# A change to a kernel

A Trainium2 kernel in raw Bass. Each change is traced through the code before it is run; then its result is given, and at the end why.

## The inputs

From the reference program:

~~~python
D_MODEL = 1024
BATCH = 1
SEQ = 512
DEPTH = 2
D_FF = 2816
DN_ALPHA = (2.0 * DEPTH) ** 0.25
DN_BETA = (8.0 * DEPTH) ** -0.25
LN_EPS = 1e-5
N_MOD = 9
RG_WIDTH = D_MODEL
RG_BLOCKS = 16
RG_BLOCK = RG_WIDTH // RG_BLOCKS
CONV_W = 4
RG_C = 8.0
GLA_HEADS = 4
GLA_DK = (D_MODEL // 2) // GLA_HEADS
GLA_DV = D_MODEL // GLA_HEADS
GLA_RANK = 16
GLA_TAU = 16.0
GLA_CHUNK = 64
EVEN_SPLITS = (RG_WIDTH, RG_WIDTH, GLA_HEADS * GLA_DK, GLA_HEADS * GLA_DK,
               GLA_HEADS * GLA_DV, GLA_HEADS * GLA_DV, GLA_RANK)
EVEN_OFFSETS = tuple(int(o) for o in np.cumsum(EVEN_SPLITS)[:-1])
EVEN_IN = sum(EVEN_SPLITS)
EVEN_MIX = RG_WIDTH + GLA_HEADS * GLA_DV
MLA_HEADS = 8
MLA_NOPE = 128
MLA_ROPE = 64
MLA_V = 128
MLA_Q_RANK = 256
MLA_KV_RANK = 128
MLA_QBLOCK = 128
ROPE_THETA = 10000.0
ODD_IN = MLA_Q_RANK + MLA_KV_RANK + MLA_ROPE
N_EVEN = (DEPTH + 1) // 2
N_ODD = DEPTH // 2
F32 = jnp.float32
GRID_W = 64
CTX_LEN = 256
HEAD_DIM = 64
D_CONV = 512
CONV_K = 31
def setup_inputs(seed=0):
    out = dict(first_inputs(seed))
    for name, value in second_inputs(seed + 1).items():
        if name != "x":
            out[name + "_2"] = value
    return out
def setup_inputs(seed=0):
    import zlib
    import numpy as np
    out = dict(_drawn_inputs(seed))
    spreads = {}
    factors = {'mod_b': 5.251,
     'conv_b': 7.623,
     'rg_ba': 8.0,
     'rg_bx': 8.0,
     'gla_wa2': 3.562,
     'gla_ba': 8.0,
     'gla_norm_g': 8.0,
     'q_norm_g': 8.0,
     'kv_norm_g': 8.0,
     'ctx_2': 4.102,
     'norm_g_2': 8.0,
     'b_ada_2': 5.991,
     'conv_b_2': 8.0,
     'cln_g_2': 8.0,
     'cln_b_2': 8.0,
     'na_q_norm_2': 8.0,
     'na_k_norm_2': 8.0,
     'na_rpb_2': 8.0,
     'wa_q_norm_2': 8.0,
     'wa_k_norm_2': 8.0,
     'wa_sink_2': 8.0}
    for name, (base, spread) in spreads.items():
        noise = np.random.default_rng([zlib.crc32(name.encode()), seed]).standard_normal(out[name].shape)
        drawn = base * np.exp(spread * noise) if base else spread * noise
        out[name] = jnp.asarray(drawn.astype(out[name].dtype))
    for name, factor in factors.items():
        out[name] = (out[name] * factor).astype(out[name].dtype)
    return out
~~~

## The kernel

This version passes the check below. Parts that the changes do not touch are left out, as marked.

~~~python
from contextlib import ExitStack
import numpy as np
import concourse.bass as bass
from concourse import mybir
F32 = mybir.dt.float32
F32R = mybir.dt.float32r
I32 = mybir.dt.int32
ALU = mybir.AluOpType
ACT = mybir.ActivationFunctionType
D = 1024
S = 512
NT = 8
LN_EPS = 1e-5
EPS = 1e-6
ALPHA = 4.0 ** 0.25
# ... lines 16 to 22 stand in the diff
    ("conv2_w", 248), ("conv2_b", 8), ("cln_g", 8), ("cln_b", 8), ("na_q", 2), ("na_k", 2), ("wa_q", 2),
    ("wa_k", 2), ("sink", 16), ("freq", 1),
]
CONST = [("ones", 128), ("bones", 128), ("rax", 128), ("ident", 128), ("rmla", 128), ("cmask", 512),
         ("causal", 512), ("wmask", 384), ("cosx", 512), ("sinx", 512)]
def places(table):
    at, out = 0, {}
# ... lines 30 to 34 left out
CONST_AT, NCONST = places(CONST)
class Lin:
    def __init__(self, name, tensor, idx, mgs, kt, k0, mt, kch, split, low, toks):
        self.name, self.tensor, self.idx, self.mgs, self.kt, self.k0 = name, tensor, idx, list(mgs), kt, k0
# ... lines 39 to 42 left out
    def first(self, m):
        return self.slab0 + (m // self.mt) * len(self.cuts)
    def ahead(self, m):
        last, n = self.first(m) + len(self.cuts) - 1, self.first(m)
# ... lines 47 to 66 left out
        self.slot, self.before = None, None
# ... lines 68 to 98 left out
    for k0 in (0, 4):
# ... lines 100 to 198 left out
        self.nc, self.ctx, self.sems, self.count, self.at, self.newest = nc, ctx, {}, {}, {}, {}
# ... lines 200 to 204 left out
        assert key not in self.at, key
        self.count[name] += by
        self.at[key] = self.newest[name[0]] = (self.sems[name], self.count[name])
# ... lines 208 to 224 left out
def _build(nc, a, out, ctx):
    te, ve, se, ge, sy = nc.tensor, nc.vector, nc.scalar, nc.gpsimd, nc.sync
    ev = Events(nc, ctx)
    at, newest = ev.at, ev.newest
    def sig(*key):
        return ev.count_up(1, key)
    def dsig(*key):
        return ev.count_up(16, key)
    def prev(engine):
        return newest[engine]
    def close(engine, phase):
        at[(engine + "_end", phase)] = newest[engine]
    def sb(name, n, dt=F32):
        return ctx.enter_context(nc.sbuf_tensor(name, [128, n], dt))
    cols = sb("cols", NCOL)
    const = sb("const", NCONST)
    modc = sb("modc", 144)
# ... lines 242 to 248 stand in the diff
        base = o0 // 8 * 8
        key = (base, o1, dt == F32R)
        if key not in cuts:
            i = len(cuts)
            with ExitStack() as inner:
                if base:
                    inner.enter_context(nc.sbuf_tensor(f"before{i}", [128, base], F32))
                cuts[key] = inner.enter_context(nc.sbuf_tensor(f"cut{i}", [128, o1 - base], dt))
        return cuts[key][:, o0 - base:o1 - base]
    def ar(o0, o1):
        return cut(o0, o1, F32)
    def rr(o0, o1):
        return cut(o0, o1, F32R)
    PS = [ctx.enter_context(nc.psum_tensor(f"ps{i}", [128, 512], F32)) for i in range(8)]
    def col(name, i=0, n=1):
        return cols[:, COL_AT[name][0] + i:COL_AT[name][0] + i + n]
    def con(name, i=0, n=None):
        o, w = CONST_AT[name]
        return const[:, o + i:o + i + (w if n is None else n)]
    def region(off, nt, n):
        return ar(off, off + nt * n).rearrange("p (t n) -> p t n", n=n)
# ... lines 270 to 273 left out
    def epsc(v):
        return small[:, 0:1] if v == LN_EPS else small[:, 1:2]
    ones, ident, one_col = con("ones"), con("ident"), small[:, 2:3]
# ... lines 277 to 284 left out
    first = [ar(F0 + 2 * D * t, F0 + 2 * D * (t + 1)) for t in range(8)]
# ... lines 286 to 298 left out
    QT, KT, VT, LR = region(F0, 4, 512), region(F0 + 2048, 4, 512), region(F0 + 4096, 4, 1024), region(F0 + 8192, 4, 512)
# ... lines 300 to 307 left out
    CQ = region(F0, 4, 512)
    QN = region(F0 + 2048, NT, 512)
    QP = region(F0 + 6144, 4, 512)
    KN = region(F0 + 8192, NT, 512)
    VM = region(F0 + 12288, 4, 1024)
    posb = ar(F0 + 16384, F0 + 16896).bitcast(I32)
    UT = [ar(23040 + 512 * i, 23040 + 512 * (i + 1)) for i in range(16)]
# ... lines 315 to 322 left out
    AG = region(P0 + 4 * CPW, 4, 768)
    Y = region(P0, NT, 768)
    P1 = P0 + 6324
    NQ, NK, NV = region(P1, 4, 768), region(P1 + 3072, 4, 768), region(P1 + 6144, 6, 512)
# ... lines 327 to 341 stand in the diff
        return UH[:, k, g[0]:g[1]], UL[:, k, g[0]:g[1]]
# ... lines 343 to 380 left out
    def sp_linear(name):
        L = LIN[name]
# ... lines 383 to 412 left out
        for _ in range(n):
# ... lines 414 to 436 left out
    bank_until, turn, bank, kept = [None] * 8, [0], {}, set()
    def pe_take(until):
        while turn[0] % 8 in kept:
            turn[0] += 1
        b = turn[0] % 8
        turn[0] += 1
        if bank_until[b] is not None:
            te.wait_ge(*(yield bank_until[b]))
        bank_until[b] = until
        return b
    def pe_weights(n):
        te.wait_ge(*(yield low_of(n) if SLABS[n].lin.split else raw_of(n)))
    def pe_linear(name, x, groups, until, ready, after=None, beside=None):
        L = LIN[name]
# ... lines 451 to 477 left out
    def pe_linear_tok(name, x, until, ready, ncol=256, c0s=(0,)):
# ... lines 479 to 520 left out
    def nothing(m):
        return
        yield
    def pe_sum(parts, lhs, n, until, key):
        b = bank[key] = yield from pe_take(until)
        for i, (t, ready) in enumerate(parts):
# ... lines 527 to 544 left out
        for i, (v, key) in enumerate(((cb, "d_cb"), (cb2, "d_c2"), (cc, "d_cc"))):
# ... lines 546 to 561 left out
        se.activation(e, e, ACT.Exp, scale=-1.0).then_inc(*sig("a_lam", 1))
# ... lines 563 to 606 left out
        ve.scalar_tensor_tensor(out=q, in0=p, scalar=2.0, in1=q, op0=ALU.mult, op1=ALU.add).then_inc(*sig("v_lam", 7))
# ... lines 608 to 621 left out
        name, tile0, _ = [x for x in ffn_parts(l, f, half) if x[1] <= tile][-1]
# ... lines 623 to 809 left out
    def dve_ln(tag, h, m, last=4):
# ... lines 811 to 876 left out
        for k0 in (0, 4):
# ... lines 878 to 991 left out
        for k0 in (0, 4):
# ... lines 993 to 1023 left out
        for k0 in (0, 4):
# ... lines 1025 to 1171 left out
            ve.tensor_tensor_scan(bc, con("cmask"), LR[:, h, :], 0.0, ALU.mult, ALU.add).then_inc(*sig("v_bc", h))
# ... lines 1173 to 1245 left out
    def pe_rope(i, x, ready, n, r):
        b = bank["p_rp", i] = yield from pe_take(("v_rp0", i))
        te.wait_ge(*(yield ready))
# ... lines 1249 to 1260 left out
    def mla_jobs():
        out = []
        for h in range(8):
            r = slice(64 * (h % 2), 64 * (h % 2) + 64)
# ... lines 1265 to 1272 stand in the diff
        for name in ab("oi"):
            after = (lambda m: pe_ln(u, "B") if m == 0 else nothing(m)) if name[-1] == "A" else None
# ... lines 1275 to 1288 left out
    def act_odd():
# ... lines 1290 to 1305 left out
        for i in range(2):
            se.wait_ge(*(yield "p_cs", i))
            se.activation(TA[2 + i], PS[bank["p_cs", i]][:, :], ACT.Sqrt, bias=epsc(LN_EPS),
                          scale=D / (256, 128)[i]).then_inc(*sig("a_cstd", i))
# ... lines 1310 to 1370 left out
    def pool_odd():
# ... lines 1372 to 1374 left out
        for t in range(NT):
            ge.wait_ge(*(yield "a_oh", t))
            ge.tensor_tensor(UL[:, t, :], QN[:, t, :], UH[:, t, :].bitcast(F32), ALU.subtract).then_inc(*sig("g_ol", t))
        yield from pool_tail(("oo",), "o", (1, 2))
    def sp_odd():
        for name in ab("oi"):
            yield from sp_linear(name)
        sy.wait_ge(*(yield "v_x", "f10", 0))
# ... lines 1383 to 1418 stand in the diff
        for i in range(n + 3):
# ... lines 1420 to 1488 stand in the diff
    def act_ctx():
# ... lines 1490 to 1522 left out
    def act_mod(l, key, src, n, off, o):
# ... lines 1524 to 1527 left out
        for t in range(NT):
            se.wait_ge(*(yield "v_rn", key, t))
            se.activation(NH[:, t, off:off + n], t512[o + t % 2][:, 0:n], ACT.Identity, bias=adac[:, i + 24 * l + t:i + 24 * l + t + 1],
                          scale=ca[:, t:t + 1]).then_inc(*sig("a_nh", key, t))
# ... lines 1532 to 1536 left out
        ve.scalar_tensor_tensor(out=ca, in0=ad[:, 8:16], scalar=1.0, in1=col("norm_g", 8 * l, 8), op0=ALU.add,
                                op1=ALU.mult).then_inc(*sig("v_ca", key))
# ... lines 1539 to 1561 left out
    def nready(l, both):
        def ready(k, gi):
# ... lines 1564 to 1569 left out
    def pe_head_sums(key, groups, o):
        for gi, g in enumerate(groups):
            n = g[1] - g[0]
# ... lines 1573 to 1595 stand in the diff
            for gi, g in enumerate(groups):
                n = g[1] - g[0]
# ... lines 1598 to 1604 stand in the diff
                ve.wait_ge(*(yield "p_hb", key, t, gi))
                xt = x[:, t, g[0]:g[1]]
                ve.scalar_tensor_tensor(out=xt, in0=xt, scalar=gcol, in1=PS[bank["p_hb", key, t, gi]][:, 0:g[1] - g[0]],
# ... lines 1608 to 1611 left out
    def act_wk_norm(l, gi):
        n0, n1 = GR[gi]
        se.wait_ge(*(yield "p_hb", ("wq", l), 3, 0))
# ... lines 1615 to 1618 left out
        se.activation(t512[0][:, 0:n1 - n0], WK[:, 0, n0:n1], ACT.Square).then_inc(*sig("a_wsq", l, gi))
        se.wait_ge(*(yield "p_ws", l, gi))
        se.activation(t512[1][:, 0:n1 - n0], PS[bank["p_ws", l, gi]][:, 0:n1 - n0], ACT.Sqrt, bias=epsc(EPS),
                      scale=1.0 / 64).then_inc(*sig("a_wstd", l, gi))
# ... lines 1623 to 1628 left out
        ve.scalar_tensor_tensor(out=WK[:, 0, n0:n1], in0=WK[:, 0, n0:n1], scalar=gq[:, 3:4], in1=r, op0=ALU.mult,
                                op1=ALU.mult).then_inc(*sig("v_wn", l, gi))
# ... lines 1631 to 1640 left out
    def dve_taps(l, n, tiles_made=4):
        plan = taps_of(l)
        for _ in range(n):
            if taps_done[l] >= len(plan) or plan[taps_done[l]][0] >= tiles_made:
                return
            t, c0, w, h0, j0 = plan[taps_done[l]]
            taps_done[l] += 1
            o = AG[:, t, h0:h0 + w]
            for j in range(j0, min(j0 + 4, 31)):
                x, c = CP[:, t, c0 + j:c0 + j + w], col("conv2_w", 124 * l + 4 * j + t)
                if j == 0:
                    ve.wait_ge(*(yield "v_cp", l, t, 0))
                    ve.tensor_scalar(o, x, c, col("conv2_b", 4 * l + t), ALU.mult, ALU.add).then_inc(*sig("v_tap", l, t, h0, j))
                else:
                    ve.wait_ge(*prev("v"))
                    ve.scalar_tensor_tensor(out=o, in0=x, scalar=c, in1=o, op0=ALU.mult, op1=ALU.add).then_inc(*sig("v_tap", l, t, h0, j))
# ... lines 1657 to 1703 left out
    def dve_conv_norm(l):
        for c0, n, h0, g in spans(l):
# ... lines 1706 to 1710 left out
            ve.reciprocal(t512[2][:, 0:n], t512[2][:, 0:n]).then_inc(*sig("v_cr", l, h0))
            ve.wait_ge(*prev("v"))
            for t in range(4):
# ... lines 1714 to 1716 left out
                ve.tensor_tensor(o, o, t512[2][:, 0:n], ALU.mult).then_inc(*sig("v_cn2", l, h0, t))
    def act_branch(l, tag, groups, close_to):
        def epilogue(m):
            for gi, g in enumerate(groups):
# ... lines 1721 to 1725 left out
                se.activation(t512[i][:, 0:n], PS[bank[(tag, l), m, gi]][:, 0:n], ACT.Silu).then_inc(*sig("a_gate", tag, l, m, gi))
                se.wait_ge(*(yield "v_bp", tag, l, m, gi))
# ... lines 1728 to 1733 stand in the diff
                ve.wait_ge(*(yield "a_gate", tag, l, m, gi))
                tb = t512[i][:, 0:n]
# ... lines 1736 to 1777 left out
    def pool_merge(l, i, ms):
# ... lines 1779 to 1818 stand in the diff
            yield from pe_rms(key, 512 if key[0] == "x" else 256, 0 if key[0] == "x" else 5)
# ... lines 1820 to 1824 left out
            te.wait_ge(*(yield "d_sel",))
# ... lines 1826 to 1848 stand in the diff
        yield from pe_wk_norm(l, 1)
        yield from pe_merge(l, 1, [3], QG, ready)
        for t in range(4):
            yield from pe_rope((l, t), WQ[:, t, 0:512], ("v_hn", ("wq", l), t, 0), 512, con("rax"))
            yield from pe_merge(l, 1, [4 + t], QG, ready)
# ... lines 1854 to 1860 stand in the diff
        yield from pe_linear(("wo", l), nrhs, QG, lambda m, gi: ("v_out", l, m, gi), lambda k, gi: [(("v_yl", "g_yl2")[k % 2], l, k)])
    def act_second(l):
        QG, full = groups_of(l), l == 0
        nq = QG[-1][1]
        for key in sums_of(l):
            x = key[0] == "x"
            if l == 0:
                ready = lambda t: ("v_x", "f11", "B", t)
            else:
                ready = lambda t: ("v_out", 0, t, 0 if x else 1)
# ... lines 1871 to 1873 left out
        def glu(m):
            if m % 2:
                t = m // 2
                se.wait_ge(*(yield "p_mm", ("glu", l), m))
                for gi, (c0, n, h0, g) in enumerate(spans(l)):
                    if t >= 2:
                        se.wait_ge(*(yield "v_cp", l, t - 2, gi))
                    se.activation(t512[2 * gi + t % 2][:, 0:n], PS[bank[("glu", l), m, gi]][:, 0:n], ACT.Sigmoid).then_inc(*sig("a_glu", l, t, gi))
# ... lines 1882 to 1888 left out
        def tok(name, dst, ncol, d0, kind):
            yield from act_slabs(LIN[name].ahead(0))
            for t in range(6):
                se.wait_ge(*(yield "p_mm", name, t, 0))
                se.activation(dst[:, t, d0:d0 + ncol], PS[bank[name, t, 0]][:, 0:ncol], ACT.Copy).then_inc(*sig(*kind, t))
# ... lines 1894 to 1896 left out
        yield from act_linear(("nk", l), to(NK, ("nk", l), "a_nk", GR))
        se.wait_ge(*(yield "v_cp", l, 3, len(QG) - 1))
# ... lines 1899 to 1907 stand in the diff
            se.wait_ge(*(yield "v_b0", l, t))
            se.activation(BH[:, t, 0:nq], BF[t % 2][:, 0:nq], ACT.Copy).then_inc(*sig("a_bh0", l, t))
# ... lines 1910 to 1913 left out
        yield from act_linear(("wq", l), to(WQ, ("wq", l), "a_wq", QG))
# ... lines 1915 to 1921 stand in the diff
        yield from act_wk_norm(l, 0)
# ... lines 1923 to 1929 stand in the diff
        se.wait_ge(*(yield "p_end", ("merged", l)))
        for m in range(NT):
            se.wait_ge(*(yield "v_y", l, 2, m, len(QG) - 1))
            se.activation(NH[:, m, 0:nq], Y[:, m, 0:nq], ACT.Copy).then_inc(*sig("a_yh2", l, m))
        yield from act_linear(("wo", l), nothing)
    def dve_second(l):
        QG, full = groups_of(l), l == 0
# ... lines 1937 to 1939 left out
        for i, nme in enumerate(("na_q", "na_k", "wa_q", "wa_k")):
            ve.tensor_scalar(gq[:, i:i + 1], col(nme, l), 0.125 if i % 2 == 0 else 1.0, None, ALU.mult).then_inc(*sig("v_gq", l, i))
# ... lines 1942 to 1965 left out
        yield from dve_linear(("nk", l), taps(3))
# ... lines 1967 to 1978 stand in the diff
# ... lines 1979 to 1992 left out
# ... lines 1993 to 1999 stand in the diff
# ... lines 2000 to 2004 left out
        for t in range(4):
            yield from dve_rope((l, t), WQ[:, t, 0:512], 512, con("cosx"), con("sinx"), t512[2], t512[3])
# ... lines 2007 to 2013 stand in the diff
# ... lines 2014 to 2024 left out
        QG = groups_of(l)
# ... lines 2026 to 2046 left out
    def sp_second(l):
        for name in (("glu", l), ("nq", l), ("nk", l), ("nv", l, 0), ("nv", l, 1)):
# ... lines 2049 to 2058 stand in the diff
            yield from sp_linear(("proj", l, 0, m))
        for name in (("ngate", l), ("wq", l), ("wk", l), ("wv", l)):
# ... lines 2061 to 2154 left out
def _consts():
# ... lines 2156 to 2180 left out
    out["sinx"][:] = np.sin(ang)
# ... lines 2182 to 2191 stand in the diff
    j = np.arange(64)[:, None]
# ... lines 2193 to 2234 left out
    kv = g["w_kv_up"][0].reshape(128, 8, 256)
# ... lines 2236 to 2281 left out
    build(nc, aps, out)
# ... lines 2283 to 2289 stand in the diff
    out = nc.dram_tensor("out_x", (D, S), F32, kind="ExternalOutput").ap()
# ... lines 2291 to 2294 left out
~~~

## The check

Each version is built for the chip and then run in the instruction-level simulator with its race detector on. The run must end, and the outputs must be finite and agree with the reference within bounds. A version can fail by a data race, a semaphore race, a deadlock, NaN or inf, wrong values, a read of memory that it has not written, or a refusal by the build. The simulator fills memory that was never written with NaN and refuses most reads of bytes that still belong to an earlier tile.

## Change 1, to the kernel above

~~~diff
--- before.py
+++ after.py
@@ -16,7 +16,7 @@
 NEG = -1e30
 NRAW = 3
 MRING = 3
-ARENA = 49000
+ARENA = 52800
 COLS = [
     ("mod_b", 144), ("ln_g", 48), ("ln_b", 48), ("conv_w", 32), ("conv_b", 8), ("rg_ba", 8), ("rg_bx", 8),
     ("rg_lam", 8), ("gla_ba", 4), ("gla_g", 2), ("q_g", 2), ("kv_g", 1), ("norm_g", 16), ("b_ada", 48),
@@ -242,7 +242,7 @@
     adac = sb("adac", 96)
     deriv = sb("deriv", 144)
     small = sb("small", 4)
-    st = sb("st", 16)
+    st = sb("st", 32)
     cuts = {}
     def cut(o0, o1, dt):
         assert o1 <= ARENA, (o0, o1)
@@ -327,15 +327,16 @@
     BH, BL = rregion(P1 + 3072, 4, 768)
     SG = region(P1 + 6144, 4, 768)
     Z0 = P1 + 9216
-    WQ, WK, WV = region(P1, 4, 768), region(Z0 + 4096, 1, 768), region(Z0 + 4864, 6, 128)
-    SBUFS = [ar(Z0 + 768 * i, Z0 + 768 * (i + 1)) for i in range(3)]
-    PBUFS = [ar(Z0 + 768 * i, Z0 + 768 * (i + 1)) for i in range(3, 5)]
-    tt_sb = ar(Z0 + 3840, Z0 + 5632)
-    assert Z0 + 5632 <= ARENA
-    t512 = [ar(Z0 + 512 * i, Z0 + 512 * (i + 1)) for i in range(11)]
+    SBUFS = [region(Z0 + 1536 * i, 2, 768) for i in range(3)]
+    PBUFS = [region(Z0 + 1536 * i, 2, 768) for i in range(3, 5)]
+    Z1 = Z0 + 7680
+    tt_sb = [ar(Z1, Z1 + 1792), ar(13312, 13312 + 1792)]
+    assert Z1 + 1792 <= ARENA
+    WQ, WK, WV = region(P1, 4, 768), region(Z1, 1, 768), region(Z1 + 768, 6, 128)
+    t512 = [ar(Z0 + 512 * i, Z0 + 512 * (i + 1)) for i in range(15)]
     BF = [ar(Z0 + 768 * i, Z0 + 768 * (i + 1)) for i in range(2)]
-    sel = [const[:, CONST_AT["rmla"][0] + 8 * t:CONST_AT["rmla"][0] + 8 * t + 8] for t in range(4)]
-    back = [const[0:8, CONST_AT["cmask"][0] + 128 * t:CONST_AT["cmask"][0] + 128 * t + 128] for t in range(4)]
+    sel = const[:, CONST_AT["rmla"][0]:CONST_AT["rmla"][0] + 32]
+    back = [const[32 * t:32 * t + 32, CONST_AT["cmask"][0]:CONST_AT["cmask"][0] + 128] for t in range(4)]
     gq = deriv[:, 96:100]
     GR = [(0, 512), (512, 768)]
     def urhs(k, g):
@@ -1265,8 +1266,8 @@
             for qb in range(4):
                 w, q = (qb + 1) * 128, slice(qb * 128, qb * 128 + 128)
                 out.append(dict(
-                    init=-3e38, scale=192.0 ** -0.5, sink=None, bufs=(UT[8:12], UT[12:14]), rows=(0, 128), out=QN[:, h, q],
-                    scores=[(w, [(QN[:, h, q], KN[:, h, 0:w]), (QP[r, h // 2, q], CQ[r, 3, 0:w])], con("causal", 512 - w, w), None)],
+                    scale=192.0 ** -0.5, bufs=(UT[8:12], UT[12:14]), out=QN[:, h, q],
+                    scores=(w, [(QN[:, h, q], KN[:, h, 0:w]), (QP[r, h // 2, q], CQ[r, 3, 0:w])], con("causal", 512 - w, w)),
                     v=[VM[:, k, h * 128:(h + 1) * 128] for k in range(qb + 1)]))
         return out
     def pe_odd(u):
@@ -1383,36 +1384,30 @@
         sy.dma_start(posb, a["positions"].to_broadcast([128, S])).then_inc(*dsig("d_pos"))
         for name in [("qn",), ("qp",), ("kn",), ("vu",)] + ab("oo"):
             yield from sp_linear(name)
-    def chunks(J):
-        n = sum(w for w, _, _, _ in J["scores"]) // 128
-        return [(b0, min(n, b0 + 4)) for b0 in range(0, n, 4)]
     def pe_attention(tag, jobs):
         n = len(jobs)
         for i in range(n + 3):
             if i < n:
-                for gi, (w, pairs, _, _) in enumerate(jobs[i]["scores"]):
-                    b = bank["p_s", tag, i, gi] = yield from pe_take(("v_max", tag, i, gi))
-                    for k, (lh, rh) in enumerate(pairs):
-                        ins = te.matmul(PS[b][:, 0:w], lh, rh, start=k == 0, stop=k == len(pairs) - 1)
-                    ins.then_inc(*sig("p_s", tag, i, gi))
+                w, pairs, _ = jobs[i]["scores"]
+                b = bank["p_s", tag, i] = yield from pe_take(("v_max", tag, i))
+                for k, (lh, rh) in enumerate(pairs):
+                    ins = te.matmul(PS[b][:, 0:w], lh, rh, start=k == 0, stop=k == len(pairs) - 1)
+                ins.then_inc(*sig("p_s", tag, i))
             if 0 <= i - 2 < n:
                 J = jobs[i - 2]
                 sbuf = J["bufs"][0][(i - 2) % len(J["bufs"][0])]
                 te.wait_ge(*(yield "v_p", tag, i - 2))
-                for ci, (b0, b1) in enumerate(chunks(J)):
-                    b = bank["p_t", tag, i - 2, ci] = yield from pe_take((("a_pt", "v_pt")[ci], tag, i - 2))
-                    for k in range(b0, b1):
-                        ins = te.transpose(PS[b][:, (k - b0) * 128:(k - b0 + 1) * 128], sbuf[:, k * 128:(k + 1) * 128], ident)
-                    ins.then_inc(*sig("p_t", tag, i - 2, ci))
+                b = bank["p_t", tag, i - 2] = yield from pe_take(("a_pt", tag, i - 2))
+                for k in range(J["scores"][0] // 128):
+                    ins = te.transpose(PS[b][:, k * 128:(k + 1) * 128], sbuf[:, k * 128:(k + 1) * 128], ident)
+                ins.then_inc(*sig("p_t", tag, i - 2))
             if 0 <= i - 3 < n:
                 J = jobs[i - 3]
                 pbuf = J["bufs"][1][(i - 3) % len(J["bufs"][1])]
                 b = bank["p_pv", tag, i - 3] = yield from pe_take(("a_av", tag, i - 3))
-                for ci in range(len(chunks(J))):
-                    te.wait_ge(*(yield ("a_pt", "v_pt")[ci], tag, i - 3))
-                p0, p1 = J["rows"]
+                te.wait_ge(*(yield "a_pt", tag, i - 3))
                 for k, vk in enumerate(J["v"]):
-                    ins = te.matmul(PS[b][p0:p1, 0:128], vk, pbuf[:, k * 128:(k + 1) * 128], start=k == 0, stop=k == len(J["v"]) - 1)
+                    ins = te.matmul(PS[b][:, 0:128], vk, pbuf[:, k * 128:(k + 1) * 128], start=k == 0, stop=k == len(J["v"]) - 1)
                 ins.then_inc(*sig("p_pv", tag, i - 3))
     def act_attention(tag, jobs):
         n = len(jobs)
@@ -1420,69 +1415,153 @@
             if i < n:
                 J = jobs[i]
                 sbuf = J["bufs"][0][i % len(J["bufs"][0])]
-                at_, nm, sm, es = sum(x[0] for x in J["scores"]), *[st[:, 4 * (i % 4) + k:4 * (i % 4) + k + 1] for k in (1, 2, 3)]
+                w, nm, sm = J["scores"][0], *[st[:, 4 * (i % 4) + k:4 * (i % 4) + k + 1] for k in (1, 2)]
                 se.wait_ge(*(yield "v_nmax", tag, i))
-                se.activation(sbuf[:, 0:at_], sbuf[:, 0:at_], ACT.Exp, bias=nm, accum_out=sm).then_inc(*sig("a_exp", tag, i))
-                if J["sink"] is not None:
-                    se.activation(es, J["sink"], ACT.Exp, bias=nm).then_inc(*sig("a_sink", tag, i))
+                se.activation(sbuf[:, 0:w], sbuf[:, 0:w], ACT.Exp, bias=nm, accum_out=sm).then_inc(*sig("a_exp", tag, i))
             if 0 <= i - 2 < n:
                 J = jobs[i - 2]
-                pbuf = J["bufs"][1][(i - 2) % len(J["bufs"][1])]
-                b0, b1 = chunks(J)[0]
-                se.wait_ge(*(yield "p_t", tag, i - 2, 0))
+                pbuf, w = J["bufs"][1][(i - 2) % len(J["bufs"][1])], J["scores"][0]
+                se.wait_ge(*(yield "p_t", tag, i - 2))
                 if i - 2 >= len(J["bufs"][1]):
                     se.wait_ge(*(yield "p_pv", tag, i - 2 - len(J["bufs"][1])))
-                se.activation(pbuf[:, 0:b1 * 128], PS[bank["p_t", tag, i - 2, 0]][:, 0:b1 * 128], ACT.Copy).then_inc(*sig("a_pt", tag, i - 2))
+                se.activation(pbuf[:, 0:w], PS[bank["p_t", tag, i - 2]][:, 0:w], ACT.Copy).then_inc(*sig("a_pt", tag, i - 2))
             if 0 <= i - 3 < n:
-                J = jobs[i - 3]
-                p0, p1 = J["rows"]
                 se.wait_ge(*(yield "p_pv", tag, i - 3))
-                se.activation(J["out"], PS[bank["p_pv", tag, i - 3]][p0:p1, 0:128], ACT.Copy).then_inc(*sig("a_av", tag, i - 3))
-    def dve_attention(tag, jobs, between=lambda i: nothing(i)):
+                se.activation(jobs[i - 3]["out"], PS[bank["p_pv", tag, i - 3]][:, 0:128], ACT.Copy).then_inc(*sig("a_av", tag, i - 3))
+    def dve_attention(tag, jobs):
         n = len(jobs)
-        for i in range(n + 3):
+        for i in range(n + 2):
             if i < n:
                 J = jobs[i]
                 ns = len(J["bufs"][0])
                 sbuf = J["bufs"][0][i % ns]
                 mx, nm = [st[:, 4 * (i % 4) + k:4 * (i % 4) + k + 1] for k in (0, 1)]
                 if i >= ns:
-                    ve.wait_ge(*(yield "p_t", tag, i - ns, len(chunks(jobs[i - ns])) - 1))
-                first_, o = J["init"], 0
-                for gi, (w, _, mask, ready) in enumerate(J["scores"]):
-                    ve.wait_ge(*(yield "p_s", tag, i, gi))
-                    if ready is not None:
-                        ve.wait_ge(*(yield ready))
-                    if gi:
-                        ve.wait_ge(*prev("v"))
-                    ve.tensor_tensor_reduce(sbuf[:, o:o + w], PS[bank["p_s", tag, i, gi]][:, 0:w], mask, J["scale"], first_,
-                                            ALU.add, ALU.max, mx).then_inc(*sig("v_max", tag, i, gi))
-                    first_, o = mx, o + w
+                    ve.wait_ge(*(yield "p_t", tag, i - ns))
+                w, _, mask = J["scores"]
+                ve.wait_ge(*(yield "p_s", tag, i))
+                ve.tensor_tensor_reduce(sbuf[:, 0:w], PS[bank["p_s", tag, i]][:, 0:w], mask, J["scale"], -3e38,
+                                        ALU.add, ALU.max, mx).then_inc(*sig("v_max", tag, i))
                 ve.wait_ge(*prev("v"))
                 if i >= 4:
-                    ve.wait_ge(*(yield "a_exp" if jobs[i - 4]["sink"] is None else "a_sink", tag, i - 4))
+                    ve.wait_ge(*(yield "a_exp", tag, i - 4))
                 ve.tensor_scalar(nm, mx, -1.0, None, ALU.mult).then_inc(*sig("v_nmax", tag, i))
             if 0 <= i - 1 < n:
                 J = jobs[i - 1]
-                sbuf = J["bufs"][0][(i - 1) % len(J["bufs"][0])]
-                o, sm, es = sum(x[0] for x in J["scores"]), *[st[:, 4 * ((i - 1) % 4) + k:4 * ((i - 1) % 4) + k + 1] for k in (2, 3)]
-                if J["sink"] is not None:
-                    ve.wait_ge(*(yield "a_sink", tag, i - 1))
-                    ve.tensor_tensor(sm, sm, es, ALU.add).then_inc(*sig("v_sum", tag, i - 1))
+                sbuf, w = J["bufs"][0][(i - 1) % len(J["bufs"][0])], J["scores"][0]
+                sm = st[:, 4 * ((i - 1) % 4) + 2:4 * ((i - 1) % 4) + 3]
+                ve.wait_ge(*(yield "a_exp", tag, i - 1))
+                ve.reciprocal(sm, sm).then_inc(*sig("v_rsum", tag, i - 1))
+                ve.wait_ge(*prev("v"))
+                ve.tensor_scalar(sbuf[:, 0:w], sbuf[:, 0:w], sm, None, ALU.mult).then_inc(*sig("v_p", tag, i - 1))
+    def stat(i, k, s=None):
+        o = 8 * (i % 4) + 2 * k
+        return st[:, o:o + 2] if s is None else st[:, o + s:o + s + 1]
+    def pe_pairs(tag, jobs):
+        n = len(jobs)
+        for i in range(n + 3):
+            if i < n:
+                J, w = jobs[i], jobs[i]["w"]
+                for s in range(2 if w else 0):
+                    b = bank["p_s", tag, i, s] = yield from pe_take(("v_max", tag, i, s))
+                    te.matmul(PS[b][:, 0:w], J["q"][s], J["k"][s], start=True, stop=True).then_inc(*sig("p_s", tag, i, s))
+                b = bank["p_sx", tag, i] = yield from pe_take(("v_max", tag, i, 3))
+                for s in range(2):
+                    ins = te.matmul(PS[b][:, 256 * s:256 * s + 256], J["q"][s], J["kx"][s], start=True, stop=True)
+                ins.then_inc(*sig("p_sx", tag, i))
+            if 0 <= i - 2 < n:
+                w, sbuf = jobs[i - 2]["w"], SBUFS[(i - 2) % 3]
+                for s in range(2 if w else 0):
+                    te.wait_ge(*(yield "a_exp", tag, i - 2, s))
+                    b = bank["p_t", tag, i - 2, s] = yield from pe_take(("a_pt", tag, i - 2, s))
+                    for k in range(0, w, 128):
+                        ins = te.transpose(PS[b][:, k:k + 128], sbuf[:, s, k:k + 128], ident)
+                    ins.then_inc(*sig("p_t", tag, i - 2, s))
+                b = bank["p_tx", tag, i - 2] = yield from pe_take(("v_pt", tag, i - 2))
+                for s in range(2):
+                    te.wait_ge(*(yield "a_exp", tag, i - 2, s))
+                    for k in range(0, 256, 128):
+                        ins = te.transpose(PS[b][:, 256 * s + k:256 * s + k + 128], sbuf[:, s, w + k:w + k + 128], ident)
+                ins.then_inc(*sig("p_tx", tag, i - 2))
+            if 0 <= i - 3 < n:
+                J, w, pbuf = jobs[i - 3], jobs[i - 3]["w"], PBUFS[(i - 3) % 2]
+                b = bank["p_pv", tag, i - 3] = yield from pe_take(("v_o", tag, i - 3))
+                te.wait_ge(*(yield "v_rsum", tag, i - 3))
+                for s in range(2):
+                    te.matmul(PS[b][64 * s:64 * s + 64, 128:256], stat(i - 3, 2, s).to_broadcast([128, 64]), ident, start=True, stop=True)
+                for s in range(2 if w else 0):
+                    te.wait_ge(*(yield "a_pt", tag, i - 3, s))
+                te.wait_ge(*(yield "v_pt", tag, i - 3))
+                nv = len(J["v"][0])
+                for k in range(nv):
+                    for s in range(2):
+                        ins = te.matmul(PS[b][64 * s:64 * s + 64, 0:128], J["v"][s][k], pbuf[:, s, k * 128:(k + 1) * 128],
+                                        start=k == 0, stop=k == nv - 1)
+                ins.then_inc(*sig("p_pv", tag, i - 3))
+    def act_pairs(tag, jobs):
+        n = len(jobs)
+        for i in range(n + 3):
+            if i < n:
+                J, sbuf = jobs[i], SBUFS[i % 3]
+                se.wait_ge(*(yield "v_nmax", tag, i))
+                for s in range(2):
+                    x = sbuf[:, s, 0:J["w"] + 256]
+                    se.activation(x, x, ACT.Exp, bias=stat(i, 1, s), accum_out=stat(i, 2, s)).then_inc(*sig("a_exp", tag, i, s))
+                for s in range(2 if J["sink"] else 0):
+                    se.activation(stat(i, 3, s), J["sink"][s], ACT.Exp, bias=stat(i, 1, s)).then_inc(*sig("a_sink", tag, i, s))
+            if 0 <= i - 2 < n:
+                w, pbuf = jobs[i - 2]["w"], PBUFS[(i - 2) % 2]
+                for s in range(2 if w else 0):
+                    se.wait_ge(*(yield "p_t", tag, i - 2, s))
+                    if i >= 4:
+                        se.wait_ge(*(yield "p_pv", tag, i - 4))
+                    se.activation(pbuf[:, s, 0:w], PS[bank["p_t", tag, i - 2, s]][:, 0:w], ACT.Copy).then_inc(*sig("a_pt", tag, i - 2, s))
+            if 0 <= i - 3 < n:
+                se.wait_ge(*(yield "p_pv", tag, i - 3))
+                se.activation(jobs[i - 3]["out"], PS[bank["p_pv", tag, i - 3]][:, 0:128], ACT.Copy).then_inc(*sig("a_av", tag, i - 3))
+    def dve_pairs(tag, jobs, between=lambda i: nothing(i)):
+        n = len(jobs)
+        for i in range(n + 3):
+            if i < n:
+                J, w, sbuf = jobs[i], jobs[i]["w"], SBUFS[i % 3]
+                if i >= 3:
+                    ve.wait_ge(*(yield "p_tx", tag, i - 3))
+                for s in range(2 if w else 0):
+                    ve.wait_ge(*(yield "p_s", tag, i, s))
+                    if J["table"]:
+                        ve.wait_ge(*(yield J["table"][s]))
+                    ve.tensor_tensor_reduce(sbuf[:, s, 0:w], PS[bank["p_s", tag, i, s]][:, 0:w], J["mask"][s], 1.0, J["first"][s],
+                                            ALU.add, ALU.max, stat(i, 0, s)).then_inc(*sig("v_max", tag, i, s))
+                for s in range(2):
+                    ve.wait_ge(*(yield "p_sx", tag, i))
+                    if w:
+                        ve.wait_ge(*(yield "v_max", tag, i, s))
+                    ve.tensor_tensor_reduce(sbuf[:, s, w:w + 256], PS[bank["p_sx", tag, i]][:, 256 * s:256 * s + 256], con("causal", 0, 256),
+                                            1.0, stat(i, 0, s) if w else J["first"][s], ALU.add, ALU.max,
+                                            stat(i, 0, s)).then_inc(*sig("v_max", tag, i, 2 + s))
+                ve.wait_ge(*prev("v"))
+                if i >= 4:
+                    ve.wait_ge(*((yield "a_sink", tag, i - 4, 1) if jobs[i - 4]["sink"] else (yield "a_exp", tag, i - 4, 1)))
+                ve.tensor_scalar(stat(i, 1), stat(i, 0), -1.0, None, ALU.mult).then_inc(*sig("v_nmax", tag, i))
+            if 0 <= i - 1 < n:
+                sm = stat(i - 1, 2)
+                if jobs[i - 1]["sink"]:
+                    ve.wait_ge(*(yield "a_sink", tag, i - 1, 1))
+                    ve.tensor_tensor(sm, sm, stat(i - 1, 3), ALU.add).then_inc(*sig("v_sum", tag, i - 1))
                     ve.wait_ge(*prev("v"))
                 else:
-                    ve.wait_ge(*(yield "a_exp", tag, i - 1))
+                    ve.wait_ge(*(yield "a_exp", tag, i - 1, 1))
                 ve.reciprocal(sm, sm).then_inc(*sig("v_rsum", tag, i - 1))
-                ve.wait_ge(*prev("v"))
-                ve.tensor_scalar(sbuf[:, 0:o], sbuf[:, 0:o], sm, None, ALU.mult).then_inc(*sig("v_p", tag, i - 1))
-            if 0 <= i - 2 < n and len(chunks(jobs[i - 2])) > 1:
-                J = jobs[i - 2]
-                pbuf = J["bufs"][1][(i - 2) % len(J["bufs"][1])]
-                b0, b1 = chunks(J)[1]
-                ve.wait_ge(*(yield "p_t", tag, i - 2, 1))
-                if i - 2 >= len(J["bufs"][1]):
-                    ve.wait_ge(*(yield "p_pv", tag, i - 2 - len(J["bufs"][1])))
-                ve.tensor_copy(pbuf[:, b0 * 128:b1 * 128], PS[bank["p_t", tag, i - 2, 1]][:, 0:(b1 - b0) * 128]).then_inc(*sig("v_pt", tag, i - 2))
+            if 0 <= i - 2 < n:
+                w, pbuf = jobs[i - 2]["w"], PBUFS[(i - 2) % 2]
+                ve.wait_ge(*(yield "p_tx", tag, i - 2))
+                if i >= 4:
+                    ve.wait_ge(*(yield "p_pv", tag, i - 4))
+                ve.tensor_copy(pbuf[:, :, w:w + 256], PS[bank["p_tx", tag, i - 2]][:, :].rearrange("p (a n) -> p a n", a=2)).then_inc(*sig("v_pt", tag, i - 2))
+            if 0 <= i - 3 < n:
+                o = jobs[i - 3]["out"]
+                ve.wait_ge(*(yield "a_av", tag, i - 3))
+                ve.tensor_tensor(o, o, PS[bank["p_pv", tag, i - 3]][:, 128:256], ALU.mult).then_inc(*sig("v_o", tag, i - 3))
             yield from between(i)
     def pe_ctx():
         yield from pe_rms(("cx", 0), 256, 5)
@@ -1573,23 +1652,21 @@
             b = bank["p_hs", key, gi] = yield from pe_take(("a_hstd", key, gi))
             for t in range(4):
                 te.wait_ge(*(yield "a_hsq", key, gi, t))
-                te.matmul(PS[b][0:8, 0:n], sel[t], t512[o + t % 2][:, 0:n], start=t == 0, stop=t == 3).then_inc(*sig("p_hs", key, gi, t))
+                te.matmul(PS[b][32 * t:32 * t + 32, 0:n], sel, t512[o + t][:, 0:n], start=True, stop=True).then_inc(*sig("p_hs", key, gi, t))
     def act_head_sums(key, x, groups, o):
         for gi, g in enumerate(groups):
             n = g[1] - g[0]
             for t in range(4):
-                if t >= 2:
-                    se.wait_ge(*(yield "p_hs", key, gi, t - 2))
-                elif gi:
-                    se.wait_ge(*(yield "p_hs", key, gi - 1, 3))
-                se.activation(t512[o + t % 2][:, 0:n], x[:, t, g[0]:g[1]], ACT.Square).then_inc(*sig("a_hsq", key, gi, t))
+                if gi:
+                    se.wait_ge(*(yield "p_hs", key, gi - 1, t))
+                se.activation(t512[o + t][:, 0:n], x[:, t, g[0]:g[1]], ACT.Square).then_inc(*sig("a_hsq", key, gi, t))
             se.wait_ge(*(yield "p_hs", key, gi, 3))
-            se.activation(t512[o + 2 + gi][0:8, 0:n], PS[bank["p_hs", key, gi]][0:8, 0:n], ACT.Sqrt, bias=epsc(EPS)[0:8],
+            se.activation(t512[o + 4 + gi][:, 0:n], PS[bank["p_hs", key, gi]][:, 0:n], ACT.Sqrt, bias=epsc(EPS),
                           scale=1.0 / 64).then_inc(*sig("a_hstd", key, gi))
     def dve_head_sums(key, groups, o):
         for gi, g in enumerate(groups):
             ve.wait_ge(*(yield "a_hstd", key, gi))
-            r = t512[o + 2 + gi][0:8, 0:g[1] - g[0]]
+            r = t512[o + 4 + gi][:, 0:g[1] - g[0]]
             ve.reciprocal(r, r).then_inc(*sig("v_hr", key, gi))
     def pe_head_scale(key, groups, o):
         for t in range(4):
@@ -1598,7 +1675,7 @@
                 b = bank["p_hb", key, t, gi] = yield from pe_take(("v_hn", key, t, gi))
                 if t == 0:
                     te.wait_ge(*(yield "v_hr", key, gi))
-                te.matmul(PS[b][:, 0:n], back[t], t512[o + 2 + gi][0:8, 0:n], start=True, stop=True).then_inc(*sig("p_hb", key, t, gi))
+                te.matmul(PS[b][:, 0:n], back[t], t512[o + 4 + gi][32 * t:32 * t + 32, 0:n], start=True, stop=True).then_inc(*sig("p_hb", key, t, gi))
     def dve_head_scale(key, x, groups, gcol):
         for t in range(4):
             for gi, g in enumerate(groups):
@@ -1728,6 +1805,7 @@
                 se.activation(BH[:, m, g[0]:g[1]], t512[i][:, 0:n], ACT.Copy).then_inc(*sig("a_bh", tag, l, m, gi))
         yield from act_linear((tag, l), epilogue)
     def dve_branch(l, tag, src, groups):
+        ve.wait_ge(*prev("v"))
         def epilogue(m):
             for gi, g in enumerate(groups):
                 n, i = g[1] - g[0], 2 * gi + m % 2
@@ -1779,40 +1857,37 @@
         for m in ms:
             yield from pool_linear(("merge", l, i, m), nothing)
             yield from pool_linear(("proj", l, i, m), nothing)
-    def ctx_scores(q, k):
-        return (256, [(q, k)], con("causal", 0, 256), None)
+    HEADS = (slice(0, 64), slice(64, 128))
+    def table_at(l, t):
+        return tt_sb[t % 2 if l else 0]
     def na_jobs(l):
         out = []
-        for h in range(8):
-            r = slice(64 * (h % 2), 64 * (h % 2) + 64)
-            vh = [NV[:, k, h * 64:(h + 1) * 64] for k in range(6)]
-            kc = NK[r, h // 2, 512:768]
+        for t in range(4):
+            vh = [[NV[:, k, (2 * t + s) * 64:(2 * t + s + 1) * 64] for k in range(6)] for s in range(2)]
             for qb in range(6 if l == 0 else 4):
-                q = NQ[r, h // 2, qb * 128:(qb + 1) * 128]
-                a0 = 896 * (h % 2) + (6 - 2 * qb) * 64
-                window = [(512, [(q, NK[r, h // 2, 0:512])], tt_sb[:, a0:a0 + 512], (f"d_tt{h % 2}", l, h))]
-                out.append(dict(init=-3e38, scale=1.0, sink=None, bufs=(SBUFS, PBUFS), rows=(r.start, r.stop), out=q,
-                                scores=(window if qb < 4 else []) + [ctx_scores(q, kc)], v=vh if qb < 4 else vh[4:6]))
+                q = slice(qb * 128, (qb + 1) * 128)
+                a0 = (6 - 2 * qb) * 64
+                out.append(dict(w=512 if qb < 4 else 0, q=[NQ[r, t, q] for r in HEADS], k=[NK[r, t, 0:512] for r in HEADS],
+                                kx=[NK[r, t, 512:768] for r in HEADS], first=(-3e38, -3e38), sink=None,
+                                mask=[table_at(l, t)[:, 896 * s + a0:896 * s + a0 + 512] for s in range(2)] if qb < 4 else None,
+                                table=[(f"d_tt{s}", l, t) for s in range(2)] if qb == 0 else None,
+                                v=vh if qb < 4 else [x[4:6] for x in vh], out=NQ[:, t, q]))
         return out
     def wa_jobs(l):
         out = []
-        for i in range(8):
-            h, kv = (i // 2) + 4 * (i % 2), i % 2
-            r = slice(64 * kv, 64 * kv + 64)
-            sk, kc = col("sink", 8 * l + h), WK[r, 0, 512:768]
-            vh = [WV[:, k, kv * 64:(kv + 1) * 64] for k in range(6)]
+        for t in range(4):
+            sk = [col("sink", 8 * l + t + 4 * s) for s in range(2)]
+            vh = [[WV[:, k, s * 64:(s + 1) * 64] for k in range(6)] for s in range(2)]
             for qb in range(6 if l == 0 else 4):
-                q = WQ[r, i // 2, qb * 128:(qb + 1) * 128]
-                k0, k1 = max(0, qb - 1), min(4, qb + 2)
-                m0, w = 128 * (k0 - qb + 1), (k1 - k0) * 128
-                window = [(w, [(q, WK[r, 0, k0 * 128:k1 * 128])], con("wmask", m0, w), None)] if qb < 4 else []
-                out.append(dict(init=sk, scale=1.0, sink=sk, bufs=(SBUFS, PBUFS), rows=(r.start, r.stop), out=q,
-                                scores=window + [ctx_scores(q, kc)], v=(vh[k0:k1] if qb < 4 else []) + vh[4:6]))
+                q = slice(qb * 128, (qb + 1) * 128)
+                k0, k1 = (max(0, qb - 1), min(4, qb + 2)) if qb < 4 else (0, 0)
+                w, m0 = (k1 - k0) * 128, 128 * (k0 - qb + 1)
+                out.append(dict(w=w, q=[WQ[r, t, q] for r in HEADS], k=[WK[r, 0, k0 * 128:k1 * 128] for r in HEADS],
+                                kx=[WK[r, 0, 512:768] for r in HEADS], first=sk, sink=sk, mask=[con("wmask", m0, w)] * 2 if w else None,
+                                table=None, v=[x[k0:k1] + x[4:6] for x in vh], out=WQ[:, t, q]))
         return out
     def groups_of(l):
         return GR if l == 0 else GR[:1]
-    def nax(l):
-        return (6 if l == 0 else 4) * 8 - 1
     def pe_second(l):
         QG, full = groups_of(l), l == 0
         for key in sums_of(l):
@@ -1826,23 +1901,23 @@
         yield from pe_head_sums(("nq", l), QG, 0)
         yield from pe_linear_tok(("nv", l, 0), nlhs, lambda t, c0: ("a_nv", l, 0, t), none)
         yield from pe_head_scale(("nq", l), QG, 0)
-        yield from pe_head_sums(("nk", l), GR, 4)
+        yield from pe_head_sums(("nk", l), GR, 6)
         yield from pe_linear_tok(("nv", l, 1), nlhs, lambda t, c0: ("a_nv", l, 1, t), none)
-        yield from pe_head_scale(("nk", l), GR, 4)
+        yield from pe_head_scale(("nk", l), GR, 6)
         te.wait_ge(*(yield "v_hn", ("nk", l), 3, 1))
         te.wait_ge(*(yield "a_nv", l, 1, 5))
-        yield from pe_attention(("na", l), na_jobs(l))
+        yield from pe_pairs(("na", l), na_jobs(l))
         yield from pe_linear(("agate", l), nrhs, QG, lambda m, gi: ("a_ag", l, m, gi), none)
         yield from pe_conv_norm(l)
         yield from pe_merge(l, 0, range(NT), QG, lambda k, gi: [(("v_bl0", "g_bl0")[k % 2], l, k)])
         yield from pe_linear(("ngate", l), nrhs, QG, lambda m, gi: ("a_gate", "ngate", l, m, gi), none)
         yield from pe_linear(("wq", l), nrhs, QG, lambda m, gi: ("a_wq", l, m, gi), none)
         yield from pe_linear(("wk", l), nrhs, GR, lambda m, gi: ("a_wk", l, gi), none)
-        yield from pe_head_sums(("wq", l), QG, 0)
+        yield from pe_head_sums(("wq", l), QG, 8)
         yield from pe_linear_tok(("wv", l), nlhs, lambda t, c0: ("a_wv", l, t), none, 128)
         ready = lambda k, gi: [("g_bl", "ngate", l, k, gi)]
         yield from pe_merge(l, 1, [0], QG, ready)
-        yield from pe_head_scale(("wq", l), QG, 0)
+        yield from pe_head_scale(("wq", l), QG, 8)
         yield from pe_merge(l, 1, [1], QG, ready)
         yield from pe_wk_norm(l, 0)
         yield from pe_merge(l, 1, [2], QG, ready)
@@ -1854,7 +1929,7 @@
         yield from pe_rope((l, 4), WK[:, 0, 0:512], ("v_wn", l, 0), 512, con("rax"))
         te.wait_ge(*(yield "v_rp", (l, 4)))
         te.wait_ge(*(yield "a_wv", l, 5))
-        yield from pe_attention(("wa", l), wa_jobs(l))
+        yield from pe_pairs(("wa", l), wa_jobs(l))
         yield from pe_linear(("wgate", l), nrhs, QG, lambda m, gi: ("a_gate", "wgate", l, m, gi), none)
         yield from pe_merge(l, 2, range(NT), QG, lambda k, gi: [("g_bl", "wgate", l, k, gi)])
         close("p", ("merged", l))
@@ -1899,9 +1974,9 @@
         se.wait_ge(*prev("a"))
         yield from act_head_sums(("nq", l), NQ, QG, 0)
         yield from tok(("nv", l, 0), NV, 256, 0, ("a_nv", l, 0))
-        yield from act_head_sums(("nk", l), NK, GR, 4)
+        yield from act_head_sums(("nk", l), NK, GR, 6)
         yield from tok(("nv", l, 1), NV, 256, 256, ("a_nv", l, 1))
-        yield from act_attention(("na", l), na_jobs(l))
+        yield from act_pairs(("na", l), na_jobs(l))
         yield from act_linear(("agate", l), to(SG, ("agate", l), "a_ag", QG, ACT.Silu))
         yield from act_conv_norm(l)
         for t in range(4):
@@ -1915,7 +1990,7 @@
         yield from act_linear(("wk", l), to(WK, ("wk", l), "a_wk", GR))
         se.wait_ge(*(yield "g_bl", "ngate", l, 3, len(QG) - 1))
         se.wait_ge(*prev("a"))
-        yield from act_head_sums(("wq", l), WQ, QG, 0)
+        yield from act_head_sums(("wq", l), WQ, QG, 8)
         yield from tok(("wv", l), WV, 128, 0, ("a_wv", l))
         yield from act_merge(l, 1, [0], QG)
         yield from act_merge(l, 1, [1], QG)
@@ -1923,7 +1998,7 @@
         yield from act_merge(l, 1, [2], QG)
         yield from act_wk_norm(l, 1)
         yield from act_merge(l, 1, range(3, 8), QG)
-        yield from act_attention(("wa", l), wa_jobs(l))
+        yield from act_pairs(("wa", l), wa_jobs(l))
         se.wait_ge(*(yield "p_mm", ("proj", l, 1, 7), 0))
         yield from act_branch(l, "wgate", QG, None)
         yield from act_merge(l, 2, range(NT), QG)
@@ -1967,12 +2042,12 @@
         yield from dve_head_sums(("nq", l), QG, 0)
         yield from tok(("nv", l, 0))
         yield from dve_head_scale(("nq", l), NQ, QG, gq[:, 0:1])
-        yield from dve_head_sums(("nk", l), GR, 4)
+        yield from dve_head_sums(("nk", l), GR, 6)
         yield from tok(("nv", l, 1))
         yield from dve_head_scale(("nk", l), NK, GR, gq[:, 1:2])
         close("v", ("heads", l))
         ve.wait_ge(*(yield "p_hb", ("nk", l), 3, 1))
-        yield from dve_attention(("na", l), na_jobs(l), lambda i: dve_taps(l, 1))
+        yield from dve_pairs(("na", l), na_jobs(l), lambda i: dve_taps(l, 2))
         yield from dve_taps(l, 99)
         yield from dve_linear(("agate", l), nothing)
         yield from dve_conv_norm(l)
@@ -1993,7 +2068,7 @@
         yield from dve_branch(l, "ngate", NQ, QG)
         yield from dve_linear(("wq", l), nothing)
         yield from dve_linear(("wk", l), nothing)
-        yield from dve_head_sums(("wq", l), QG, 0)
+        yield from dve_head_sums(("wq", l), QG, 8)
         yield from low_slabs("v", ve, LIN["wv", l].ahead(0))
         yield from dve_merge(l, 1, [0], QG)
         yield from dve_head_scale(("wq", l), WQ, QG, gq[:, 2:3])
@@ -2007,7 +2082,7 @@
             yield from dve_merge(l, 1, [4 + t], QG)
         yield from dve_rope((l, 4), WK[:, 0, 0:512], 512, con("cosx"), con("sinx"), t512[2], t512[3])
         ve.wait_ge(*(yield "p_mm", ("proj", l, 1, 7), 0))
-        yield from dve_attention(("wa", l), wa_jobs(l))
+        yield from dve_pairs(("wa", l), wa_jobs(l))
         yield from dve_branch(l, "wgate", WQ, QG)
         yield from dve_merge(l, 2, range(NT), QG)
         for m in range(0, NT, 2):
@@ -2049,10 +2124,12 @@
             yield from sp_linear(name)
         sy.wait_ge(*(yield "v_end", ("heads", l)))
         sy.wait_ge(*(yield "p_hb", ("nk", l), 3, 1))
-        for h in range(8):
-            if h >= 2:
-                sy.wait_ge(*(yield "v_max", ("na", l), (6 if l == 0 else 4) * (h - 2) + 3, 0))
-            sy.dma_start(tt_sb[:, 896 * (h % 2):896 * (h % 2 + 1)], a["rpb"][l, h]).then_inc(*dsig(f"d_tt{h % 2}", l, h))
+        for t in range(4):
+            last, per = t - (2 if l else 1), 4 if l else 6
+            for s in range(2):
+                if last >= 0:
+                    sy.wait_ge(*(yield "v_max", ("na", l), per * last + 3, s))
+                sy.dma_start(table_at(l, t)[:, 896 * s:896 * (s + 1)], a["rpb"][l, 2 * t + s]).then_inc(*dsig(f"d_tt{s}", l, t))
         yield from sp_linear(("agate", l))
         for m in range(NT):
             yield from sp_linear(("merge", l, 0, m))
@@ -2182,10 +2259,9 @@
     return np.concatenate([out[n] for n, _ in CONST], 1)
 def _sel():
     out = np.zeros((128, 640), np.float32)
-    for t in range(4):
-        for i in range(2):
-            out[64 * i:64 * i + 64, 8 * t + 2 * t + i] = 1.0
-            out[2 * t + i, 128 + 128 * t + 64 * i:128 + 128 * t + 64 * i + 64] = 1.0
+    for i in range(2):
+        out[64 * i:64 * i + 64, i] = 1.0
+        out[i::32, 128 + 64 * i:128 + 64 * i + 64] = 1.0
     return out
 def _rpb(r):
     L = r.shape[0]
@@ -2283,7 +2359,7 @@
 def kernel(**inputs):
     import concourse.bacc as _bacc
     from concourse.bass_utils import run_bass_kernel_spmd as _run
-    nc = _bacc.Bacc("TRN2", target_bir_lowering=False, num_devices=1)
+    nc = _bacc.Bacc("TRN2", target_bir_lowering=False, num_devices=1, dynamic_dma_scratch_size=1024)
     arrays = {f"in_{k}": np.ascontiguousarray(v) for k, v in layout(inputs).items()}
     aps = {k[3:]: nc.dram_tensor(k, v.shape, mybir.dt.from_np(v.dtype), kind="ExternalInput").ap()
            for k, v in arrays.items()}
~~~

### Trace

1. The hunks, in order.
 - `ARENA` goes from 49000 to 52800 words and `st` from 16 to 32.
 - `SBUFS` and `PBUFS` become pair buffers of 1536 words. `Z1 = Z0 + 7680` holds `WK`, `WV` and `tt_sb[0]`. A second table sits at word 13312. `t512` has 15 entries. `sel` and `back` are laid out by quadrant.
 - The MLA jobs and `pe/act/dve_attention` lose their sink, init and multi-group parts.
 - `stat`, `pe_pairs`, `act_pairs` and `dve_pairs` are new: two heads per job, banks `p_s`, `p_sx`, `p_t`, `p_tx`, `p_pv`.
 - Head sums use `t512[o..o+3]` and `t512[o+4+gi]`, with offsets 0, 6 and 8.
 - `dve_branch` gains a wait. `na_jobs` and `wa_jobs` are rebuilt, `na_jobs` with `table_at`. `sp_second` issues table DMAs per pair on `d_tt0` and `d_tt1`. `_sel` is rewritten. The DMA scratch becomes 1024.

2. Does the space close? `cols` is 144+48+48+32+8+8+8+8+4+2+2+1+16+48 = 377, plus 248+8+8+8+8+16+1 = 297, so 674. `const` is 3072. The rest is 144+96+144+4+32 = 420. With the arena this is 674+3072+420+52800 = 56966 words, or 227864 bytes. The partition has 229376; less 1024 of scratch that leaves about 228,200, so about 300 bytes stay free. The same sum before was 212600 of about 212,800. It fits, small rounding included. `P0` is in left-out lines, so `Z1 + 1792 <= ARENA` cannot be added up.

3. Head sums. `sel` is 32 columns; columns 0 and 1 pick the halves and the others are zero. Tile t writes PSUM rows 32t to 32t+31 with `start=True`, a separate quadrant each time, so no clear hurts another tile. ACT then reads all 128 rows, all written; the zero rows give sqrt(EPS), which is finite. `out[i::32, 128+64*i:...]` puts row 32t+i in `back[t]`, with K=32 and operands both starting at partition 32t. The values match the old form. `t512[o+t]` at `gi=1` is guarded by `p_hs key gi-1 t`. The highest index is 8+4+1 = 13, within 15.

4. `st` slots. `stat(i,3,1)` for i%4=3 is column 24+6+1 = 31, in range. ACT accumulates into `stat(i+4,2)` after it has waited `p_pv` of job i in trip i+3, so PE has read the reciprocal. DVE rewrites `stat(i,1)` after `a_sink` or `a_exp` of i-4. The second reduction takes `stat(i,0,s)` as its initial value only after waiting `v_max i s`, which the same-engine read needs. All of these close.

5. Bank turn. A full trip takes 2+1+2+1+1 = 7 banks. Take k waits for the reader of take k-8, always of an earlier trip. For trip i+1, `p_s0` waits `v_o` of job i-4; `t1` waits `a_pt` of i-2, which ACT gives in trip i; `pv` waits `v_pt` of i-2, given by DVE in trip i. Neither ACT nor DVE in trip i needs PE trip i+1. There is no cycle. A trip with w=0 takes fewer banks, which only lengthens the distance.

6. Buffer reuse. Job 3 writes `SBUFS[0]` after `p_tx` of job 0, issued after `p_t` of job 0 on PE, whose matmuls complete in program order. Pbuf of job 2 is written after `p_pv` of job 0 (i=4) by both ACT and DVE. `v_o` waits `a_av` before it multiplies in place, and `p_pv`'s bank is held until `v_o`. The new `ve.wait_ge(*prev("v"))` in `dve_branch` covers its read of the last `v_o` result.

7. The PV bank. The denominator matmul writes columns 128:256 from `stat(...).to_broadcast([128, 64])` against `ident`, giving rsum[n] on all 64 rows. The value matmuls then start over columns 0:128 in quadrants 64s. The interleaved s=0 and s=1 groups lie in different quadrants, so the clears stay apart. The normalization is right.

8. The `p_sx` bank. s=0 uses partitions 0:64 as contraction rows and s=1 uses 64:128, both writing all 128 partitions of `PS[b]` back to back. The Trainium skill, on PSUM bank collisions, says that two TensorE writes from different row tiles of one tiling mode into one bank and quadrant raise an error. Columns 0:256 and 256:512 are disjoint, but the rule is per bank. It is a real hazard on the chip. Whether a simulator that orders PE by its queue marks it is not shown.

9. Table DMAs at l=0: `last = t - 1`. t=0 goes at once; t=1 waits `v_max` of job 3, for each s. Job 3 (qb=3) is the last with a table, since qb=4 and 5 have w=0. DVE waited `d_tt{s}` for t=0 before job 0's reduction, so each semaphore has one transfer in flight. This closes.

10. Table DMAs at l=1: `last = t - 2`. t=0 gives last=-2: `d_tt0` and `d_tt1` are issued with no wait. t=1 gives last=-1: `if last >= 0` is false, so both are issued again with no wait, to `tt_sb[1]`. Does the name tell them apart? `dsig(f"d_tt{s}", l, t)` has the name `d_tt0` for both t. `self.count[name] += by` and `(self.sems[name], self.count[name])` keep one semaphore per name. After four transfers at l=0 the counter is 64. The targets are 80 for t=0 and 96 for t=1.

11. DVE at job 0 of l=1 waits `d_tt0 >= 80`. Two transfers are in flight, each adding 16 through engines that finish apart. The skill's DMA page says such a wait can pass on the later DMA's early completions, and that issue order on one queue is not completion order. Nothing orders t=1's increments after DVE's wait at 80. The old code used `h % 2` in the name and waited `v_max` of h-2 before reusing it, so h=0 and h=1 had separate semaphores. That protection is gone for t=0 and t=1.

12. Does a line between the issues close it? The loop body for t=1 has only the false `if` and `sy.dma_start`. The two waits before the loop, on `v_end` and `p_hb`, precede both issues. None closes it. t=2 waits `v_max` of job 3, but t=1 may still be pending then too.

13. The table at word 13312: its earlier owner is in left-out lines, so no claim is made. `tt_sb[0]` over `WK` and `WV` at l=1 is written after `p_hb` of `nk` at l=1, later than the last PE read in `wa` at l=0.

14. Weighing. The arithmetic, space, statistics and bank turns close. The `p_sx` row tiles are met earlier but may not be marked. The unordered increments on `d_tt0` and `d_tt1` at l=1 are structural on every schedule, and a detector would report a wait that different increments can meet. A semaphore race is forecast.

Verdict before the run: it fails with a semaphore race (chance of passing: 27 in 100).

### Result

The version failed with a data race.

~~~text
PsumBankConflict: PSUM bank conflict (core 0): PE WRITE(ps7) and the earlier PE WRITE(ps7) both use PSUM bank 7, partitions 0-31, and nothing orders them: the earlier instruction is PE instruction #12055 and engine PE is only synchronized with PE instructions through #12052. PSUM collision: two Tensor Engine matmuls from different row tiles (stationary operands at SBUF partitions 0 and 64, tiling mode 64x128) write the same PSUM bank quadrant (partitions 0-127 and 0-127) without ordering. The PE array runs different row tiles of one tiling mode concurrently; on trn2 this is NRT error 1004 (PSUM_COLLISION) at 4 or more fp32 columns per matmul and silently wrong sums at 1-2 columns.
Prior Instruction I-24291 :  PE Matmult wait:S[v_norm]>=90 out=[dt.float32@ps7_set:[[512, 128], [1, 256]]] in=[dt.float32@cut79_set+516:[[3076, 64], [1, 256]], dt.float32@cut78_set+4:[[3076, 64], [1, 128]]] start_tensor_calc=True stop_tensor_calc=True tile_size=(64, 128) tile_position=(0, 0) 
Current Instruction I-24292 :  PE Matmult out=[dt.float32@ps7_set+256:[[512, 128], [1, 256]]] in=[dt.float32@cut79_set+197380:[[3076, 64], [1, 256]], dt.float32@cut78_set+196868:[[3076, 64], [1, 128]]] start_tensor_calc=True stop_tensor_calc=True tile_size=(64, 128) tile_position=(64, 0)  update:S[p_sx]++1
~~~

## Trying a fix

Step 8 found it: the stationary operands at partitions 0 and 64 are `J["q"][0]` and `J["q"][1]`, I-24291 and I-24292, both writing ps7 through `p_sx`. The second must wait for the first. Step 11's `d_tt` race is mended too, with one semaphore per table slot.

~~~diff
--- before.py
+++ after.py
@@ -1468,6 +1468,7 @@
                 b = bank["p_sx", tag, i] = yield from pe_take(("v_max", tag, i, 3))
                 for s in range(2):
-                    ins = te.matmul(PS[b][:, 256 * s:256 * s + 256], J["q"][s], J["kx"][s], start=True, stop=True)
-                ins.then_inc(*sig("p_sx", tag, i))
+                    if s:
+                        te.wait_ge(*prev("p"))
+                    te.matmul(PS[b][:, 256 * s:256 * s + 256], J["q"][s], J["kx"][s], start=True, stop=True).then_inc(*sig("p_sx", tag, i, s))
             if 0 <= i - 2 < n:
                 w, sbuf = jobs[i - 2]["w"], SBUFS[(i - 2) % 3]
@@ -1534,5 +1535,5 @@
                                             ALU.add, ALU.max, stat(i, 0, s)).then_inc(*sig("v_max", tag, i, s))
                 for s in range(2):
-                    ve.wait_ge(*(yield "p_sx", tag, i))
+                    ve.wait_ge(*(yield "p_sx", tag, i, 1))
                     if w:
                         ve.wait_ge(*(yield "v_max", tag, i, s))
@@ -1871,5 +1872,5 @@
                                 kx=[NK[r, t, 512:768] for r in HEADS], first=(-3e38, -3e38), sink=None,
                                 mask=[table_at(l, t)[:, 896 * s + a0:896 * s + a0 + 512] for s in range(2)] if qb < 4 else None,
-                                table=[(f"d_tt{s}", l, t) for s in range(2)] if qb == 0 else None,
+                                table=[(f"d_tt{t % 2}", l, t, 1)] * 2 if qb == 0 else None,
                                 v=vh if qb < 4 else [x[4:6] for x in vh], out=NQ[:, t, q]))
         return out
@@ -2130,5 +2131,5 @@
                 if last >= 0:
                     sy.wait_ge(*(yield "v_max", ("na", l), per * last + 3, s))
-                sy.dma_start(table_at(l, t)[:, 896 * s:896 * (s + 1)], a["rpb"][l, 2 * t + s]).then_inc(*dsig(f"d_tt{s}", l, t))
+                sy.dma_start(table_at(l, t)[:, 896 * s:896 * (s + 1)], a["rpb"][l, 2 * t + s]).then_inc(*dsig(f"d_tt{t % 2}", l, t, s))
         yield from sp_linear(("agate", l))
         for m in range(NT):
~~~

PE waits for the first `p_sx` matmul's completion before the second, and DVE reads only after both. Each table wait counts both halves; the slot's next transfers follow a `v_max` behind that wait. No semaphore name, bank or space is added, and neither wait can form a cycle. What remains is a fault the first hid: the left-out owner of word 13312, or reuse of `t512` in left-out lines. Chance of passing: 77 in 100.

The patched version passed the check.

The run bears the ordering out: the two `p_sx` matmuls still share a bank, but the second starts after the first has completed, a cure that gives up their overlap. It is not proven on a chip, where nothing was run. The `d_tt` hunks were not tested alone. "one semaphore per table slot" fits only l=1: at l=0, `tt_sb[t % 2 if l else 0]` gives one slot under both semaphores. Head 0 now also waits for head 1's table.

## Why change 1 failed

The rule comes from the Trainium skill's page on PSUM, and the message repeats it: two TensorE matmuls from different row tiles of one tiling mode may not write one PSUM bank quadrant unordered. Columns do not separate them. Before the change a job held one head and `pe_take` gave each score group a bank, so a reader's wait lay between two heads in one bank. A chip would be harmed: at this width the page gives error 1004. Not run on a chip.

The trace in hindsight. Step 8 found the exact lines and rule, then set them aside with "Whether a simulator that orders PE by its queue marks it is not shown". Step 14 repeated this as "may not be marked". The rule that step 8 cites already rules out queue order between different row tiles of one tiling mode, and the check runs a race detector, which reported the conflict as a data race.

The ranking should have followed. The verdict of failure was right, but the semaphore race forecast in step 14 is not the fault that was reported. The `p_sx` pair is met from the first `na` job on, whatever the schedule, while the table semaphore fault of steps 10 to 12 needs l=1.

That second fault is real by the rule for shared semaphores: the increments of t=1 are ordered neither after the wait at 80 nor after the increments which that wait counted. No run showed whether the detector marks it, since the first stopped earlier. The patched version does not have it: `d_tt{t % 2}` separates t=0 from t=1, and each wait counts both halves of its table.

The recounts hold: 227864 bytes, about 300 free, 7 banks in a full trip, and targets 80 and 96.

To carry over. When work that sits on different partition ranges is packed together, check that matmuls from different row tiles of one tiling mode, here K=64 from partitions 0 and 64, never write the same PSUM bank quadrant unless a wait or an explicit drain orders the later after the earlier. Disjoint columns and PE queue order do not separate different row tiles of one tiling mode.
